# A change to a kernel

A Trainium2 kernel in Tile for eight cores. Each change is traced through the code before it is run; then its result is given, and at the end why.

## The inputs

From the reference program:

~~~python
D_MODEL = 2048
BATCH = 1
SEQ = 256
DEPTH = 2
RMS_EPS = 1e-6
GLA_WIDTH = D_MODEL // 2
GLA_HEADS = 4
GLA_KEY_WIDTH = GLA_WIDTH // 2
GLA_DK = GLA_KEY_WIDTH // GLA_HEADS
GLA_DV = GLA_WIDTH // GLA_HEADS
GLA_GATE_RANK = 16
GLA_GATE_TAU = 16.0
GLA_CHUNK = 64
GLA_SPLITS = (GLA_KEY_WIDTH, GLA_KEY_WIDTH, GLA_WIDTH, GLA_WIDTH, GLA_GATE_RANK)
GLA_COLS = sum(GLA_SPLITS)
RWKV_WIDTH = D_MODEL - GLA_WIDTH
RWKV_HEAD = 64
RWKV_HEADS = RWKV_WIDTH // RWKV_HEAD
RWKV_DECAY_LORA = max(32, int(round(1.8 * RWKV_WIDTH ** 0.5 / 32)) * 32)
RWKV_AAA_LORA = max(32, int(round(1.8 * RWKV_WIDTH ** 0.5 / 32)) * 32)
RWKV_GATE_LORA = max(32, int(round(0.6 * RWKV_WIDTH ** 0.8 / 32)) * 32)
RWKV_SPLITS = (RWKV_WIDTH, RWKV_WIDTH, RWKV_WIDTH, RWKV_DECAY_LORA, RWKV_AAA_LORA, RWKV_GATE_LORA)
RWKV_COLS = sum(RWKV_SPLITS)
RWKV_LN_EPS = RWKV_HEAD * 1e-5
MIX_IN_COLS = GLA_COLS + RWKV_COLS
MOBA_HEADS = 16
MOBA_HD = D_MODEL // MOBA_HEADS
MOBA_BLOCK = 256
~~~

The reference program's inputs, by name, type and shape, before any split over the cores:

~~~text
x: bfloat16 [1, 256, 2048]
norm_mix: bfloat16 [2, 2048]
norm_ffn: bfloat16 [2, 2048]
norm_final: bfloat16 [2048]
mix_in_w: bfloat16 [1, 2048, 6448]
gla_gate_w2: bfloat16 [1, 16, 512]
gla_gate_b: bfloat16 [1, 512]
gla_norm: bfloat16 [1, 256]
rwkv_mu: bfloat16 [1, 3360]
rwkv_w0: bfloat16 [1, 1024]
rwkv_w2: bfloat16 [1, 64, 1024]
rwkv_a0: bfloat16 [1, 1024]
rwkv_a2: bfloat16 [1, 64, 1024]
rwkv_g2: bfloat16 [1, 160, 1024]
rwkv_k_k: bfloat16 [1, 1024]
rwkv_k_a: bfloat16 [1, 1024]
rwkv_r_k: bfloat16 [1, 16, 64]
rwkv_ln_w: bfloat16 [1, 1024]
rwkv_ln_b: bfloat16 [1, 1024]
mix_out_w: bfloat16 [1, 2048, 2048]
attn_qkv_w: bfloat16 [1, 2048, 6144]
attn_out_w: bfloat16 [1, 2048, 2048]
ffn_gate_w: bfloat16 [2, 2048, 5632]
ffn_up_w: bfloat16 [2, 2048, 5632]
ffn_down_w: bfloat16 [2, 5632, 2048]
~~~

## The kernel

This version passes the check below. Parts that the changes do not touch are left out, as marked.

~~~python
import math
import numpy as np
from concourse import mybir
import concourse.bass as bass
AX = ("core_a", "core_b", "hbm")
BF = mybir.dt.bfloat16
F32 = mybir.dt.float32
U16 = mybir.dt.uint16
I32 = mybir.dt.int32
ACT = mybir.ActivationFunctionType
OP = mybir.AluOpType
XY = mybir.AxisListType
PE = mybir.EngineType.PE
ORD = {PE, mybir.EngineType.DVE, mybir.EngineType.Activation}
G8 = [list(range(8))]
KAPPA = -0.6065306597126334
K2 = 0.5 * KAPPA
SYNC = mybir.DependencyInfo(mybir.DependencyClass.Sync, mybir.DependencyReason.DATA)
NOSYNC = mybir.DependencyInfo(mybir.DependencyClass.NoSync, mybir.DependencyReason.DATA)
def input_shard_spec():
    col = (None, None, AX)
    return {
        "mix_in_w": col, "mix_out_w": col, "attn_out_w": col,
        "ffn_gate_w": col, "ffn_up_w": col, "ffn_down_w": (None, AX, None),
        "norm_ffn": (None, AX), "norm_final": (AX,),
        "rwkv_w0": (None, AX), "rwkv_a0": (None, AX), "rwkv_k_k": (None, AX), "rwkv_k_a": (None, AX),
        "rwkv_ln_w": (None, AX), "rwkv_ln_b": (None, AX), "rwkv_r_k": (None, AX, None),
        "rwkv_w2": col, "rwkv_a2": col, "rwkv_g2": col,
        "gla_gate_w2": (None, None, ("core_a", "core_b")), "gla_gate_b": (None, ("core_a", "core_b")),
        "gla_norm": (None, "hbm"),
    }
EARLY = ("dl", "twa", "sqk", "th", "km", "rn", "kn", "am", "E2", "fk", "sg")
MERGE = ("n2", "d20", "d21", "d30", "d31", "dl00", "dl01", "dl10", "dl11", "X00", "X01", "X10", "X11")
def const_tables():
# ... lines 35 to 39 left out
    def blk(b):
        return (i[:, None] // b == i[None, :] // b).astype(np.float32)
# ... lines 42 to 47 left out
    cb = np.concatenate(cols + [hm, ones, ones], 1)
    t = i[:, None]
    s = np.arange(256)[None, :]
    D = (s - (t + 128)).astype(np.float32)
    M = np.where(D <= 0, 0.0, -1e30).astype(np.float32)
# ... lines 53 to 58 left out
C_M4, C_B8, C_LEV, C_B64, C_HM, C_ONE = 0, 512, 640, 1152, 1280, 1282
def kernel(tc, ins, outs):
# ... lines 61 to 67 left out
    pid = nc.partition_id()
    V, S, T, GP = nc.vector, nc.scalar, nc.tensor, nc.gpsimd
    dma = nc.sync.dma_start
    NCB = cb_np.shape[1]
    with tc.sbuf_pool(name="wp", bufs=1) as wp, tc.sbuf_pool(name="sb", bufs=1) as sb, \
# ... lines 73 to 76 left out
        def ov(h, region, shape, dt, name):
            n = int(np.prod(shape[1:])) * (4 if dt == F32 else 2)
            o = bump.get((h, region), 6688 if region == "m" else 0)
            bump[(h, region)] = o + (n + 31) // 32 * 32
            return (mx0, mx1)[h].tile(shape, dt, name=name, offset=o)
        later_tiles = {}
        def lt(h, shape, dt, name):
            if (h, name) not in later_tiles:
                later_tiles[(h, name)] = ov(h, "l", shape, dt, f"{name}_l{h}")
            return later_tiles[(h, name)]
        def pt(name, bank):
            return psp.tile([128, 512], F32, name=name, tag=f"{bank}_{half[0]}")
        def ptb(name, bank):
            return psp.tile([128, 8, 128], BF, name=name, tag=f"{bank}_{half[0]}")
        def mm(out, lhsT, rhs, start=True, stop=True):
            return T.matmul(out, lhsT, rhs, start=start, stop=stop)
        def rsqrt_mean(y, ss, n, eps, nm):
            t = sb.tile([128, 2], F32, name="nt_" + nm)
            V.tensor_scalar(t[:, 0:1], ss, 0.5 / n, 0.5 * eps, OP.mult, OP.add)
            V.tensor_scalar(y.bitcast(I32), t[:, 0:1].bitcast(I32), -0.5, 1597463007.0 - 2.0 ** 22, OP.mult, OP.add)
            for _ in range(2):
                V.scalar_tensor_tensor(t[:, 1:2], y, t[:, 0:1], y, OP.mult, OP.mult)
                V.scalar_tensor_tensor(y, t[:, 1:2], 1.5, y, OP.subtract, OP.mult)
        g2 = nc.gpsimd.dma_start
        idt = sb.tile([128, 128], BF, name="idt")
        pr0 = sb.tile([16, 128], BF, name="pr0")
        x_sb = [sb.tile([128, 2048], BF, name=f"x_sb{h}", tag=f"t1{h}") for h in range(2)]
        wm = wp.tile([128, 16, 806], BF, name="wm", tag="w_a")
        def ld_wm(a, b):
            dma(out=wm[:, a:b, :], in_=ins["mix_in_w"][0, a * 128:b * 128, :].rearrange("(k p) c -> p k c", p=128))
        q2 = nc.scalar.dma_start
        pr = sb.tile([12, 128], BF, name="pr")
# ... lines 109 to 119 left out
        ident = idt[:]
        lw2 = sb.tile([128, 5, 128], BF, name="lw2")
        V.memset(lw2[:], 0.0)
        for r_, nm in ((6, "rwkv_w0"), (7, "rwkv_a0"), (8, "rwkv_k_k"), (9, "rwkv_k_a"), (11, "gla_gate_b")):
# ... lines 124 to 128 left out
        cb = sb.tile([128, NCB], BF, name="cb")
# ... lines 130 to 132 left out
        pr2 = sb.tile([6, 128], BF, name="pr2")
        dma(out=pr2[0:2, :], in_=ins["norm_mix"][1, bass.ds(pid * 256, 256)].rearrange("(k p) -> k p", p=128))
        dma(out=pr2[2:6, :], in_=ins["norm_ffn"][:, :].rearrange("l (k p) -> (l k) p", p=128))
        fb = sb.tile([128, 640], BF, name="fb")
# ... lines 137 to 140 left out
        def wdma(out, in_, gate=None):
            i = dma(out=out, in_=in_)
            if gate:
                tc.add_manual_dep(i.ins, pins[gate].ins.name, SYNC, reason="gate")
            if len(flight) >= 3:
                tc.add_manual_dep(i.ins, flight[-3].ins.name, SYNC, reason="throttle")
            elif flight_gate:
                tc.add_manual_dep(i.ins, flight_gate[0].ins.name, SYNC, reason="gate")
            flight.append(i)
        flight_gate = []
        wmo = wp.tile([128, 16, 256], BF, name="wmo", tag="w_o")
        wg, wu, wd = [None, None], [None, None], [None, None]
        def load_mo():
            for c in range(4):
                wdma(wmo[:, 4 * c:4 * c + 4, :], ins["mix_out_w"][0, c * 512:(c + 1) * 512, :].rearrange("(k p) c -> p k c", p=128))
        def load_gu(l):
            wg[l] = [wp.tile([128, 2, 704], BF, name=f"wg{l}{c}", tag=f"w_g{c}") for c in range(8)]
            wu[l] = [wp.tile([128, 2, 704], BF, name=f"wu{l}{c}", tag=f"w_u{c}") for c in range(8)]
            for c in range(8):
                wdma(wg[l][c][:], ins["ffn_gate_w"][l, c * 256:(c + 1) * 256, :].rearrange("(k p) c -> p k c", p=128))
                wdma(wu[l][c][:], ins["ffn_up_w"][l, c * 256:(c + 1) * 256, :].rearrange("(k p) c -> p k c", p=128))
        def load_dn(l):
            wd[l] = wp.tile([128, 6, 2048], BF, name=f"wd{l}", tag="w_a")
            for k in range(5):
                wdma(wd[l][:, k, :], ins["ffn_down_w"][l, k * 128:(k + 1) * 128, :], "qk1" if l and k == 0 else None)
            wdma(wd[l][0:64, 5, :], ins["ffn_down_w"][l, 640:704, :])
# ... lines 167 to 170 left out
        pb0 = sb.tile([128, 16], BF, name="pb0")
        V.tensor_copy(pb0[:], p0[:, 0, 0:16])
        hres = [sb.tile([128, 2, 128], F32, name=f"hres{h}") for h in range(2)]
        Pgb = wp.tile([128, 2, 8, 806], BF, name="Pgb", tag="w_p")
        Pg = [Pgb[:, h, :, :] for h in range(2)]
        xgb = sb.tile([128, 2, 16, 128], BF, name="xgb", tag="t2")
        pps, sss, pk_ = {}, {}, {}
        def x_tr(h, c):
            half[0] = h
            p = ptb(f"xt{h}{c}", f"c{c}")
            for k in range(8):
                T.transpose(p[:, k, :], x_sb[h][:, (8 * c + k) * 128:(8 * c + k + 1) * 128], ident)
            for a in (0, 4):
                k = 8 * c + a
                V.tensor_tensor(xgb[:, h, k:k + 4, :], p[:, a:a + 4, :], pb0[:, k:k + 4].unsqueeze(2).to_broadcast([128, 4, 128]), OP.mult)
        def x_ss(h):
            ss = sss[h] = sb.tile([128, 2], F32, name=f"ssx{h}")
            sq = (mx0, mx1)[h].tile([128, 2048], BF, name=f"sqx{h}", offset=2048)
            S.activation(sq[:], x_sb[h][:], ACT.Square, accum_out=ss[:, 0:1])
            rsqrt_mean(ss[:, 1:2], ss[:, 0:1], 2048, 1e-6, f"x{h}")
            half[0] = h
            pps[h] = [pt(f"pp{h}{j}", "bg"[j]) for j in range(2)]
        def proj_k(h, k):
            for j in range(2):
                i = mm(pps[h][j][:, 0:403], xgb[:, h, k, :], wm[:, k, j * 403:(j + 1) * 403], k == 0, k == 15)
                if j == 0:
                    pk_[h, k] = i
        def proj_send(h):
            ss, pp = sss[h], pps[h]
            po = (mx0, mx1)[h].tile([128, 806], BF, name=f"po{h}", offset=6144)
            S.activation(po[:, 0:403], pp[0][:, 0:403], ACT.Copy, scale=ss[:, 1:2])
            i = V.tensor_scalar(po[:, 403:806], pp[1][:, 0:403], ss[:, 1:2], None, OP.mult)
            if h == 0:
                flight_gate.append(i)
            with tc.collective(replica_groups=G8, shared_outs=[Pg[h]], sems=1, stream=f"s{h}") as cc:
                i = cc.remote_dma_broadcast_einops(Pg[h], po[:], remote_sem=cc.sems[0], repeat="R p f -> S p R f")
                cc.wait_inc(cc.sems[0], i, acquire=[Pg[h]])
        def own_x(h):
            half[0] = h
            p = ptb(f"xr{h}", "g")
            for c in range(2):
                T.transpose(p[:, c, :], x_sb[h][:, bass.ds(pid * 256 + c * 128, 128)], ident)
            S.copy(hres[h][:], p[:, 0:2, :])
            if h == 0:
                T.transpose(p[:, 2, 0:6], pr2[:, :], ident[0:6, 0:6])
                V.tensor_copy(pf[:, 0:5], p[:, 2, 0:5])
                V.tensor_copy(pf[:, 17:18], p[:, 2, 5:6])
        x_ss(0)
        x_ss(1)
        with tc.manual_schedule(engines={PE}):
# ... lines 221 to 241 left out
        pf = sb.tile([128, 28], F32, name="pf")
# ... lines 243 to 252 left out
        gc16 = sb.tile([128, 2], F32, name="gc16")
        V.memset(gc16[:, 0:1], -1.0 / 16)
        V.memset(gc16[:, 1:2], 1.0 / 16)
        rkb = sb.tile([128, 2], BF, name="rkb")
        V.tensor_scalar(rkb[:], cb[:, C_HM:C_HM + 2], pf[:, 15:16], None, OP.mult)
        ones_t = sb.tile([128, 128], F32, name="ones_t")
        V.memset(ones_t[:], 1.0)
        ones_f = ones_t[:]
        m4 = cb[:, C_M4:C_M4 + 512].bitcast(U16)
        m8 = cb[:, C_B8:C_B8 + 128].bitcast(U16)
        minc = cb[:, C_M4 + 128:C_M4 + 256].bitcast(U16)
        one_b = cb[:, C_ONE:C_ONE + 1]
        stA = {}
        trw = [sb.tile([128, 6, 132], BF, name=f"trw{h}") for h in range(2)]
        V.memset(trw[0][:, :, 0:1], 0.0)
        attm_ = [sb.tile([128, 128], BF, name=f"attm{h}") for h in range(2)]
        sc4_ = [[sb.tile([128, 4, 128], BF, name=f"sc4{h}{j}") for j in range(2)] for h in range(2)]
        nd1_ = [sb.tile([128, 2, 128], BF, name=f"nd1{h}") for h in range(2)]
        CS_ = [sb.tile([128, 129], F32, name=f"CS{h}") for h in range(2)]
        for h in range(2):
# ... lines 273 to 276 left out
            V.memset(CS_[h][:, 0:1], 0.0)
        lns, tanhs, pins, later = {}, {}, {}, []
        def mixer(h, oT):
            half[0] = h
            P = Pg[h].rearrange("p r f -> p (r f)")
            attm, sc4, nd1, CS = attm_[h], sc4_[h], nd1_[h], CS_[h]
            def w(shape, dt, nm):
                reg = "e" if nm in EARLY else "t" if nm in MERGE else "m"
                return ov(h, reg, shape, dt, f"{nm}_{h}")
            def after(pin, i):
                if h == 1:
                    tc.add_manual_dep(i.ins, pins[pin].ins.name, NOSYNC, reason="order")
            def before(k, i):
                if h == 0:
                    tc.add_manual_dep(pk_[1, k].ins, i.ins.name, NOSYNC, reason="order")
            def tanh(out, in_, **kw):
                i = S.activation(out, in_, ACT.Tanh, **kw)
                if h == 1:
                    for l in lns[0]:
                        tc.add_manual_dep(i.ins, l.ins.name, NOSYNC, reason="act table")
                tanhs.setdefault(h, []).append(i)
            def ln(out, in_, **kw):
                i = S.activation(out, in_, ACT.Ln, **kw)
                tc.add_manual_dep(i.ins, lnset.ins.name, NOSYNC, reason="act table")
                lns.setdefault(h, []).append(i)
            hd = pid // 2
            pr_ = ptb(f"prw{h}", "b")
            i = T.transpose(pr_[:, 3, :], P[:, 6160:6288], ident)
            if h == 1:
                tc.add_manual_dep(i.ins, pins["sc0"].ins.name, NOSYNC, reason="order")
            T.transpose(pr_[:, 4, :], P[:, 6288:6416], ident)
            T.transpose(pr_[:, 5, :], P[:, 6320:6448], ident)
            for j in range(3):
                before(7, T.transpose(pr_[:, j, :], P[:, bass.ds(pid * 128 + 3088 + 1024 * j, 128)], ident))
            tr = trw[h]
            if h == 1:
                V.tensor_copy(tr[:, :, 0:1], trw[0][:, :, 128:129])
            V.tensor_copy(tr[:, 3:6, 1:129], pr_[:, 3:6, :])
            S.copy(tr[:, 0:3, 1:129], pr_[:, 0:3, :])
            pg = ptb(f"pgla{h}", "g")
            T.transpose(pg[0:16, 2, :], P[:, 3072:3088], ident)
            T.transpose(pg[:, 0, :], P[:, bass.ds(hd * 128, 128)], ident)
            before(8, T.transpose(pg[:, 1, :], P[:, bass.ds(hd * 128 + 512, 128)], ident))
            lr = w([128, 6, 128], BF, "lr")
            dl = w([128, 6, 128], BF, "dl")
            V.tensor_tensor(dl[:, 3:6, :], tr[:, 3:6, 0:128], tr[:, 3:6, 1:129], OP.subtract)
            def shift(j):
                V.scalar_tensor_tensor(lr[:, j, :], dl[:, j, :], pf[:, 5 + j:6 + j], tr[:, j, 1:129], OP.mult, OP.add)
            shift(3)
            twa = w([128, 128], BF, "twa")
            tanh(twa[:], lr[:, 3, :])
            pwa = pt(f"pwa{h}", "c0")
            before(9, mm(pwa[:, 128:256], lw2[:, 1, :], lr[:, 3, :]))
            before(10, mm(pwa[:, 0:128], lw2[:, 0, :], twa[:]))
            V.tensor_tensor(dl[:, 0:3, :], tr[:, 0:3, 0:128], tr[:, 0:3, 1:129], OP.subtract)
            shift(1)
            th = w([128, 2, 128], F32, "th")
            tanh(th[:, 0, :], pwa[:, 0:128], scale=0.5, bias=pf[:, 18:19])
            tanh(th[:, 1, :], pwa[:, 128:256], scale=0.5, bias=pf[:, 19:20])
            sqk = w([128, 128], BF, "sqk")
            S.activation(sqk[:], lr[:, 1, :], ACT.Square, scale=pf[:, 13:14])
            pk = pt(f"pk{h}", "c1")
            before(12, mm(pk[:, 0:128], cb[:, C_B64:C_B64 + 128], sqk[:]))
            shift(0)
            V.tensor_tensor_scan(CS[:, 1:129], ones_f, th[:, 0, :], 0.0, OP.add, OP.add)
            km = w([128, 2], F32, "km")
            V.tensor_scalar(km[:], pf[:, 23:25], CS[:, 64:65], None, OP.mult)
            rn = w([128, 128], F32, "rn")
            V.tensor_scalar(rn[:], pk[:, 0:128], 1e-24, None, OP.max)
            shift(4)
            shift(5)
            for j in (2,):
                m_ = pf[:, 5 + j:6 + j]
                GP.tensor_scalar(lr[:, j, :], dl[:, j, :], m_, None, OP.mult)
                GP.tensor_tensor(lr[:, j, :], lr[:, j, :], tr[:, j, 1:129], OP.add)
            sg = w([128, 2, 128], F32, "sg")
            sgb = w([128, 2, 128], BF, "sgb")
            tanh(sg[:], lr[:, 4:6, :], scale=0.5)
            og = P[:, bass.ds(pid * 128 + 2048, 128)]
            gq = w([128, 128], F32, "gq")
            tanh(gq[:], og, scale=0.5)
            gl = w([16, 128], BF, "gl")
            V.tensor_copy(gl[:], pg[0:16, 2, :])
            qk_ = w([128, 2, 128], BF, "qkT")
            S.copy(qk_[:], pg[:, 0:2, :])
            pz = pt(f"pz{h}", "g")
            before(12, mm(pz[:, 0:128], lw2[0:16, 4, :], gl[:]))
            az = w([128, 128], F32, "az")
            S.activation(az[:], pz[:, 0:128], ACT.Abs, bias=pf[:, 16:17])
            S.activation(az[:], az[:], ACT.Exp, scale=-1.0)
            la = w([128, 128], F32, "la")
            V.tensor_scalar(la[:], pz[:, 0:128], pf[:, 16:17], 0.0, OP.add, OP.min)
            lnset = S.preload_act_table_set("natural_log_exp_and_others")
            for t_ in tanhs[h]:
                tc.add_manual_dep(lnset.ins, t_.ins.name, NOSYNC, reason="act table")
            ln(rn[:], rn[:], scale=2.0 ** 20)
            S.activation(rn[:], rn[:], ACT.Exp, scale=-0.5, bias=pf[:, 22:23])
            E1 = w([128, 129], F32, "E1")
            E2 = w([128, 128], F32, "E2")
            S.activation(E1[:], CS[:], ACT.Exp, scale=K2, bias=km[:, 0:1])
            S.activation(E2[:], CS[:, 1:129], ACT.Exp, scale=-K2, bias=km[:, 1:2])
            ln(az[:], az[:], bias=1.0)
            fk = w([128, 128], F32, "fk")
            S.activation(fk[:], th[:, 1, :], ACT.Identity, scale=pf[:, 20:21], bias=pf[:, 21:22])
            V.tensor_tensor(fk[:], fk[:], lr[:, 1, :], OP.mult)
            am = w([128, 128], F32, "am")
            S.activation(am[:], th[:, 1, :], ACT.Identity, scale=-0.5, bias=pf[:, 25:26])
            kn = w([128, 128], F32, "kn")
            V.scalar_tensor_tensor(kn[:], lr[:, 1, :], pf[:, 13:14], rn[:], OP.mult, OP.mult)
            V.tensor_tensor(am[:], am[:], kn[:], OP.mult)
            rk = w([128, 2, 128], BF, "rk")
            bt = w([128, 128], BF, "bt")
            kt = w([128, 128], BF, "kt")
            V.tensor_tensor(rk[:, 0, :], kn[:], E1[:, 0:128], OP.mult)
            V.tensor_tensor(bt[:], am[:], E2[:], OP.mult)
            V.tensor_tensor(rk[:, 1, :], lr[:, 0, :], E1[:, 1:129], OP.mult)
            V.tensor_tensor(kt[:], fk[:], E2[:], OP.mult)
            rkk = w([128, 128], BF, "rkk")
            GP.tensor_tensor(rkk[:], lr[:, 0, :], fk[:], OP.mult)
            psc = [pt(f"psc{h}{j}", f"c{j}") for j in range(2)]
            for j in range(2):
                q = slice(64 * j, 64 * j + 64)
                mm(psc[j][:, 256:512], bt[q, :], rk[q, :, :])
            for j in range(2):
                V.copy_predicated(nd1[:, j, :], m8, psc[j][:, 256:384])
            for j in range(2):
                q = slice(64 * j, 64 * j + 64)
                pins[f"sc{h}"] = mm(psc[j][:, 0:256], kt[q, :], rk[q, :, :])
            pn = ptb(f"pn{h}", "b")
            for j in range(2):
                T.transpose(pn[:, j, :], nd1[:, j, :], ident)
            nd0 = w([128, 2, 128], BF, "nd0")
            S.copy(nd0[:], pn[:, 0:2, :])
            p1 = w([128, 2, 2, 128], BF, "p1")
            after("oT0", GP.tensor_tensor(p1[:, :, 1, :], nd1[:], ident.unsqueeze(1).to_broadcast([128, 2, 128]), OP.add))
            V.tensor_tensor(p1[:, :, 0, :], nd0[:], ident.unsqueeze(1).to_broadcast([128, 2, 128]), OP.add)
            S.activation(sgb[:], sg[:], ACT.Identity, scale=0.5, bias=pf[:, 26:27])
            for j in range(2):
                V.copy_predicated(sc4[j][:].rearrange("p a t -> p (a t)"), m4, psc[j][:])
            lv = w([128, 2, 4, 128], BF, "lv")
            for j in range(2):
                i = GP.tensor_tensor(lv[:, j, :, :], sc4[j][:, 2, :].unsqueeze(1).to_broadcast([128, 4, 128]),
                                 cb[:, C_LEV:C_LEV + 512].rearrange("p (l t) -> p l t", l=4), OP.mult)
                after("oT0", i)
            def evac(j, dst, src):
                if h == 0 and j == 1:
                    V.tensor_copy(dst, src)
                else:
                    S.copy(dst, src)
            pa = pt(f"pa{h}", "b")
            pav = pa[:].rearrange("p (j a t) -> p j a t", j=2, a=2)
            for j in range(2):
                mm(pav[:, j, 0, :], nd1[:, j, :], nd0[:, j, :])
                mm(pav[:, j, 1, :], nd0[:, j, :], nd1[:, j, :])
            n2 = w([128, 2, 2, 128], BF, "n2")
            S.copy(n2[:], pav[:])
            def grow(name, j, d, parts, extra=None):
                p = pt(name, f"c{j}")
                v = p[:, 0:384].rearrange("p (a t) -> p a t", a=3)
                with tc.manual_schedule(engines={PE}):
                    mm(v[:, 0:2, :], ident, d, True, False)
                    for a_ in range(2):
                        mm(v[:, a_, :], parts[a_][0], parts[a_][1], False, a_ == 1)
                    if extra:
                        mm(v[:, 2, :], extra[0], extra[1])
                return v
            ds = []
            for j in range(2):
                v = grow(f"pb{h}{j}", j, p1[:, j], ((n2[:, j, 1, :], p1[:, j, 0, :]), (p1[:, j, 0, :], n2[:, j, 1, :])),
                         (n2[:, j, 0, :], n2[:, j, 1, :]))
                d = w([128, 3, 128], BF, f"d2{j}")
# ... lines 448 to 464 left out
            def solve_rhs():
                s0 = None
                if h == 1:
                    s0 = w([128, 128], BF, "s0")
                    em = w([128, 1], F32, "em")
                    S.activation(em[:], CS[:, 64:65], ACT.Exp, scale=K2)
                    V.tensor_scalar(s0[:], stA["rw"][:], em[:], None, OP.mult)
                prh = pt(f"prh{h}", "g")
                with tc.manual_schedule(engines={PE}):
                    if h == 1:
                        mm(prh[:, 0:128], rk[:, 0, :], s0[:], True, False)
                    for j in range(2):
                        v_ = slice(64 * j, 64 * j + 64)
                        mm(prh[:, v_], sc4[j][:, 0, :], vt[:, 0, v_], h == 0, h == 0 or j == 1)
                rhs = w([128, 128], BF, "rhs")
                S.copy(rhs[:], prh[:, 0:128])
                return s0, rhs
            if h == 0:
                s0, rhs = solve_rhs()
            pG = pt(f"pG{h}", "g")
            mm(pG[:, 0:128], sgb[:, 0, :], lw2[:, 2, :], True, False)
            mm(pG[:, 0:128], sgb[:, 1, :], lw2[:, 3, :], False, True)
            mm(pG[:, 128:130], rkk[:], rkb[:])
            bon = w([128, 130], F32, "bon")
            S.copy(bon[:], pG[:, 0:130])
            BB = w([128, 128], F32, "BB")
            LG = w([128, 128], F32, "LG")
            for j in range(2):
                v_ = slice(64 * j, 64 * j + 64)
                V.scalar_tensor_tensor(BB[:, v_], vt[:, 0, v_], bon[:, 128 + j:129 + j], fb[:, 128 + 64 * j:192 + 64 * j], OP.mult, OP.add)
            after("oT0", GP.tensor_tensor(BB[:], BB[:], bon[:, 0:128], OP.mult))
            after("oT0", GP.tensor_tensor(LG[:], fb[:, 0:128], bon[:, 0:128], OP.mult))
            for l in range(4):
                for j in range(2):
                    d = ds[j]
                    px = pt(f"px{h}{l}{j}", f"c{j}")
                    i = mm(px[:, 0:128], lv[:, j, l, :], d[:, 0, :])
                    if h == 1 and l == 0:
                        tc.add_manual_dep(i.ins, pins["op0"].ins.name, NOSYNC, reason="order")
                    if h == 1 and l == 1:
                        later.append(i)
                    X = w([128, 128], BF, f"X{l % 2}{j}")
                    evac(j, X[:], px[:, 0:128])
                    dn = w([128, 2, 128], BF, f"dl{l % 2}{j}")
                    if l < 3:
                        v = grow(f"py{h}{l}{j}", j, d[:, 0:2, :], ((d[:, 1, :], X[:]), (X[:], d[:, 1, :])))
                        evac(j, dn[:], v[:, 0:2, :])
                    else:
                        py = pt(f"py{h}{l}{j}", f"c{j}")
                        with tc.manual_schedule(engines={PE}):
                            mm(py[:, 0:128], ident, d[:, 1, :], True, False)
                            mm(py[:, 0:128], X[:], d[:, 1, :], False, True)
                        evac(j, dn[:, 1, :], py[:, 0:128])
                    ds[j] = dn
            if h == 1:
                s0, rhs = solve_rhs()
            pu = pt(f"pu{h}", "b")
            for j in range(2):
                v_ = slice(64 * j, 64 * j + 64)
                mm(pu[:, v_], ds[j][:, 1, :], rhs[:, v_])
            U = w([128, 128], BF, "U")
            S.copy(U[:], pu[:, 0:128])
            pY = pt(f"pY{h}", "c0")
            with tc.manual_schedule(engines={PE}):
                if h == 1:
                    mm(pY[:, 0:128], rk[:, 1, :], s0[:], True, False)
                    for j in range(2):
                        v_ = slice(64 * j, 64 * j + 64)
                        mm(pY[:, v_], sc4[j][:, 1, :], vt[:, 0, v_], False, False)
                    for j in range(2):
                        v_ = slice(64 * j, 64 * j + 64)
                        mm(pY[:, v_], sc4[j][:, 3, :], U[:, v_], False, j == 1)
                else:
                    for j in range(2):
                        v_ = slice(64 * j, 64 * j + 64)
                        mm(pY[:, v_], sc4[j][:, 1, :], vt[:, 0, v_], True, False)
                        mm(pY[:, v_], sc4[j][:, 3, :], U[:, v_], False, True)
            st = w([128, 2, 6], F32, "st")
            mv = w([128, 2, 2], F32, "mv")
            rs = w([128, 2], F32, "rs")
            yn = w([128, 128], F32, "yn")
            oc = w([128, 2, 128], BF, "oc")
# ... lines 547 to 549 left out
            for j in range(2):
                V.bn_aggr(mv[:, j, :], st[:, j, :])
            for j in range(2):
                v_ = slice(64 * j, 64 * j + 64)
                V.scalar_tensor_tensor(yn[:, v_], pY[:, v_], mv[:, j, 0:1], LG[:, v_], OP.subtract, OP.mult)
            i = S.activation(rs[:], mv[:, :, 1], ACT.Ln, bias=pf[:, 27:28])
            tc.add_manual_dep(i.ins, lnset.ins.name, NOSYNC, reason="act table")
            S.activation(rs[:], rs[:], ACT.Exp, scale=-0.5)
            for j in range(2):
                v_ = slice(64 * j, 64 * j + 64)
                lasty = V.scalar_tensor_tensor(oc[:, 1, v_], yn[:, v_], rs[:, j:j + 1], BB[:, v_], OP.mult, OP.add)
            if h == 0:
                pS = pt("pS", "c1")
                with tc.manual_schedule(engines={PE}):
                    mm(pS[:, 0:128], vt[:, 1, :], vt[:, 0, :], True, False)
                    mm(pS[:, 0:128], vt[:, 2, :], U[:], False, True)
                srw = sb.tile([128, 128], F32, name="srw")
                V.scalar_tensor_tensor(srw[:], pS[:, 0:128], E1[:, 128:129], cb[:, C_B64:C_B64 + 128], OP.mult, OP.mult)
                stA["rw"] = srw
            GP.tensor_scalar(gq[:], gq[:], 0.5, 0.5, OP.mult, OP.add)
            GP.tensor_tensor(gq[:], gq[:], og, OP.mult)
            GP.tensor_tensor(gq[:], gq[:], fb[:, 256:384], OP.mult)
            V.tensor_tensor(la[:], la[:], az[:], OP.subtract)
            gc = w([128, 128], F32, "gc")
            V.tensor_tensor_scan(gc[:], ones_f, la[:], 0.0, OP.mult, OP.add)
            gm = w([128, 2], F32, "gm")
            V.tensor_scalar(gm[:], gc16[:], gc[:, 63:64], None, OP.mult)
            gE = w([128, 2, 128], F32, "gE")
            S.activation(gE[:, 0, :], gc[:], ACT.Exp, scale=1.0 / 16, bias=gm[:, 0:1])
            S.activation(gE[:, 1, :], gc[:], ACT.Exp, scale=-1.0 / 16, bias=gm[:, 1:2])
            qt = w([128, 128], BF, "qt")
            ktl = w([128, 128], BF, "ktl")
# ... lines 582 to 592 left out
                V.tensor_scalar(gs0[:], stA["gl"][:], gem[:], None, OP.mult)
# ... lines 594 to 606 left out
            if h == 0:
# ... lines 608 to 615 left out
                sgl = sb.tile([128, 256], F32, name="sgl")
# ... lines 617 to 619 left out
            for c in range(2):
                i = T.transpose(pot[:, c, :], oc[:, c, :], ident)
                tc.add_manual_dep(i.ins, lasty.ins.name, NOSYNC, reason="order")
            pins[f"oT{h}"] = S.copy(oT[:], pot[:, 0:2, :])
        bias = sb.tile([128, 2, 256], F32, name="bias")
        def make_bias():
            cf = lt(0, [128, 512], F32, "cf")
            slo = sb.tile([128, 2], F32, name="slo")
            g2(out=cf[:], in_=cf_d[:, 0:512])
            g2(out=slo[:], in_=sl_d[bass.ds(pid, 1), :].to_broadcast([128, 2]))
            g2(out=fb[:, 384:640], in_=ins["norm_final"][:].unsqueeze(0).to_broadcast([128, 256]))
            for j in range(2):
                i = V.scalar_tensor_tensor(bias[:, j, :], cf[:, 0:256], slo[:, j:j + 1], cf[:, 256:512], OP.mult, OP.add)
                tc.add_manual_dep(i.ins, pins["ff00"].ins.name, NOSYNC, reason="order")
        def gather(h, dst, src):
            with tc.collective(replica_groups=G8, shared_outs=[dst], sems=1, stream=f"s{h}") as cc:
                i = cc.remote_dma_broadcast_einops(dst, src, remote_sem=cc.sems[0], repeat="R p f -> S p R f")
                cc.wait_inc(cc.sems[0], i, acquire=[dst])
        def a2a(h, dst, src):
            with tc.collective(replica_groups=G8, shared_outs=[dst], sems=1, stream=f"s{h}") as cc:
                i = cc.remote_dma_broadcast_einops(dst, src, remote_sem=cc.sems[0], rearrange="R p S f -> S p R f")
                cc.wait_inc(cc.sems[0], i, acquire=[dst])
        oTt = [sb.tile([128, 2, 128], BF, name=f"oT{h}") for h in range(2)]
        oAllb = sb.tile([128, 2, 8, 256], BF, name="oAllb", tag="t2")
        oAll = [oAllb[:, h, :, :] for h in range(2)]
        pay = [sb.tile([128, 258], BF, name=f"pay{h}") for h in range(2)]
        hAll = [lt(h, [128, 8, 258], BF, "hAll") for h in range(2)]
        zrt = [sb.tile([128, 8, 256], BF, name=f"zr{h}", tag=f"t1{h}") for h in range(2)]
# ... lines 648 to 650 left out
        def hi_lo(h, ss):
            V.tensor_copy(pay[h][:, 256:257], ss)
            V.tensor_tensor(pay[h][:, 257:258], ss, pay[h][:, 256:257], OP.subtract)
        def gcols(stage):
            return ((2, 3), (0, 1), (4, 17))[stage]
        phs = {}
        def sqs(h, stage):
            half[0] = h
            sqh = lt(h, [128, 256], BF, "sqh")
            g = gcols(stage)
            S.activation(sqh[:].rearrange("p (c t) -> p c t", c=2), hres[h][:], ACT.Square)
            for c in range(2):
                V.tensor_scalar(pay[h][:, c * 128:(c + 1) * 128], hres[h][:, c, :], pf[:, g[c]:g[c] + 1], None, OP.mult)
        def pss(h):
            half[0] = h
            sqh = lt(h, [128, 256], BF, "sqh")
            p = pt(f"pss{h}", "b")
            for c in range(2):
                mm(p[:, 0:1], sqh[:, c * 128:(c + 1) * 128], one_b, c == 0, c == 1)
            hi_lo(h, p[:, 0:1])
            gather(h, hAll[h][:], pay[h][:])
        def og(h):
            gather(h, oAll[h], oTt[h][:].rearrange("p c t -> p (c t)"))
        def op(h, wo, mixer_order):
            half[0] = h
            ps_ = [pt(f"pop{h}{c}", f"c{c}") for c in range(2)]
            with tc.manual_schedule(engines={PE}):
                for c in range(2):
                    for n in range(16):
                        R, cc_ = n // 2, n % 2
                        kt_ = cc_ * 8 + R if mixer_order else 2 * R + cc_
                        pins[f"op{h}"] = mm(ps_[c][:, 0:128], wo[:, kt_, c * 128:(c + 1) * 128], oAll[h][:, R, cc_ * 128:(cc_ + 1) * 128], n == 0, n == 15)
            for c in range(2):
                V.tensor_tensor(hres[h][:, c, :], ps_[c][:, 0:128], hres[h][:, c, :], OP.add)
        def rstd(h):
            half[0] = h
            r = sb.tile([128, 4], F32, name=f"r{h}")
            V.reduce_sum(r[:, 0:1], hAll[h][:, :, 256:258], axis=XY.XY)
            rsqrt_mean(r[:, 1:2], r[:, 0:1], 2048, 1e-6, f"r{h}")
            return r
        fst, rs_ = {}, {}
        def rst(h, f):
            r = rs_[h] = rstd(h)
            if f:
                V.tensor_scalar(r[:, 2:3], r[:, 1:2], 0.5, None, OP.mult)
                V.tensor_tensor(r[:, 3:4], r[:, 2:3], r[:, 1:2], OP.mult)
# ... lines 697 to 709 left out
        def silu(h, j):
            act = lt(h, [128, 704], BF, "act")
            sgt = lt(h, [128, 704], F32, "sgt")
            r = rs_[h]
            pgt, pup = fst[h]
            js = slice(j * 384, 384 + j * 320)
            nj = 384 - 64 * j
            S.activation(sgt[:, js], pgt[:, 0:nj], ACT.Tanh, scale=r[:, 2:3])
            V.scalar_tensor_tensor(sgt[:, js], sgt[:, js], 1.0, pgt[:, 0:nj], OP.add, OP.mult)
            V.scalar_tensor_tensor(act[:, js], pup[:, 0:nj], r[:, 3:4], sgt[:, js], OP.mult, OP.mult)
# ... lines 720 to 766 left out
        kT = sb.tile([128, 2, 256], BF, name="kT")
        vT = [sb.tile([128, 256], BF, name=f"vT{h}") for h in range(2)]
# ... lines 769 to 786 left out
        def pqt(h):
            half[0] = h
            qk = lt(h, [128, 512], BF, "qk")
            pq = ptb(f"pqT{h}", "b")
            for j in range(4):
                T.transpose(pq[:, j, :], qk[:, j * 128:(j + 1) * 128], ident)
            qT = lt(h, [128, 2, 128], BF, "qT")
            S.copy(qT[:], pq[:, 0:2, :])
            V.tensor_copy(kT[:, :, h * 128:(h + 1) * 128], pq[:, 2:4, :])
# ... lines 796 to 808 left out
        def soft(h):
            nk = 128 * (h + 1)
            lg, mx = lt(h, [128, 2, 256], F32, "lg"), lt(h, [128, 2], F32, "mx")
            pe_ = lt(h, [128, 2, 256], BF, "pe_")
            sm = lt(h, [128, 2], F32, "sm")
            for j in range(2):
                S.activation(pe_[:, j, 0:nk], lg[:, j, 0:nk], ACT.Exp, bias=mx[:, j:j + 1], accum_out=sm[:, j:j + 1])
            V.reciprocal(sm[:], sm[:])
            dg = lt(h, [128, 2, 128], BF, "dg")
            for j in range(2):
                V.tensor_scalar(dg[:, j, :], ident, sm[:, j:j + 1], None, OP.mult)
        def ppt(h):
            half[0] = h
            pe_ = lt(h, [128, 2, 256], BF, "pe_")
            dg = lt(h, [128, 2, 128], BF, "dg")
            pp_ = pt(f"ppt{h}", "b")[:].rearrange("p (a t) -> p a t", a=4)
            n = 0
            for j in range(2):
                for b in range(h + 1):
                    mm(pp_[:, n, :], pe_[:, j, b * 128:(b + 1) * 128], dg[:, j, :])
                    n += 1
            pT = lt(h, [128, 4, 128], BF, "pT")
            V.tensor_copy(pT[:, 0:n, :], pp_[:, 0:n, :])
        def poa(h):
            half[0] = h
            pT = lt(h, [128, 4, 128], BF, "pT")
            po = pt(f"poa{h}", "c0")
            n = 0
            with tc.manual_schedule(engines={PE}):
                for j in range(2):
                    for b in range(h + 1):
                        mm(po[:, j * 128:(j + 1) * 128], vT[b][:, j * 128:(j + 1) * 128], pT[:, n, :], b == 0, b == h)
                        n += 1
            S.copy(oTt[h][:], po[:, 0:256].rearrange("p (c t) -> p c t", c=2))
            og(h)
        hts = {}
        def fin1(h):
            half[0] = h
            hf = lt(h, [128, 256], F32, "hf")
            V.tensor_tensor(hf[:], phs[h][:, 0:256], hts[h][:].rearrange("p c t -> p (c t)"), OP.add)
            sqf = lt(h, [128, 256], BF, "sqh")
            ssf = sb.tile([128, 1], F32, name=f"ssf{h}")
            S.activation(sqf[:], hf[:], ACT.Square, accum_out=ssf[:])
            V.tensor_tensor(pay[h][:, 0:256], hf[:], fb[:, 384:640], OP.mult)
            hi_lo(h, ssf[:])
            gather(h, hAll[h][:], pay[h][:])
        def fin2(h):
            r = rstd(h)
            o = osb_
            def v(a, b):
                return o[:, h, a * 256:b * 256].rearrange("p (r f) -> p r f", r=b - a)
            S.activation(v(0, 3), hAll[h][:, 0:3, 0:256], ACT.Copy, scale=r[:, 1:2])
            V.tensor_scalar(v(3, 8), hAll[h][:, 3:8, 0:256], r[:, 1:2], None, OP.mult)
            nc.scalar.dma_start(out=outs[0][0, h * 128:(h + 1) * 128, 0:768], in_=o[:, h, 0:768])
            dma(out=outs[0][0, h * 128:(h + 1) * 128, 768:2048], in_=o[:, h, 768:2048])
        def res_tok(h):
            half[0] = h
            idf_t = lt(h, [128, 128], F32, "idf")
            V.tensor_copy(idf_t[:], ident)
            idf = idf_t[:]
            p = pt(f"prt{h}", "g")
            hb = lt(h, [128, 2, 128], F32, "htok")
            for c in range(2):
                T.transpose(p[:, c * 128:(c + 1) * 128], hres[h][:, c, :], idf)
            V.tensor_copy(hb[:], p[:, 0:256].rearrange("p (c t) -> p c t", c=2))
            hts[h] = hb
# ... lines 875 to 881 left out
        wqkv = wp.tile([128, 16, 3, 256], BF, name="wqkv", tag="w_p")
# ... lines 883 to 888 left out
        for i in later:
            tc.add_manual_dep(i.ins, pins["ff00"].ins.name, NOSYNC, reason="order")
# ... lines 891 to 893 left out
        with tc.manual_schedule(engines=ORD):
            silu(0, 1)
            op(1, wmo, True)
            wao = wp.tile([128, 16, 256], BF, name="wao", tag="w_o")
# ... lines 898 to 962 left out
            osb_ = sb.tile([128, 2, 2048], BF, name="o_sb", tag="t2")
# ... lines 964 to 992 left out
~~~

## The check

Each version is built for the chip and then run in the instruction-level simulator with its race detector on. The run must end, and the outputs must be finite and agree with the reference within bounds. A version can fail by a data race, a semaphore race, a deadlock, NaN or inf, wrong values, a read of memory that it has not written, or a refusal by the build. The simulator fills memory that was never written with NaN and refuses most reads of bytes that still belong to an earlier tile. Tile gives a tile its slot at its first write; tiles of one tag take their slots in the order in which the code first writes them, while other ready work may be reordered; a deadlock over slots is found when the kernel is built.

## Change 1, to the kernel above

~~~diff
--- before.py
+++ after.py
@@ -279,10 +279,14 @@
         def mixer(h, oT):
             half[0] = h
             P = Pg[h].rearrange("p r f -> p (r f)")
+            merge = {}
             attm, sc4, nd1, CS = attm_[h], sc4_[h], nd1_[h], CS_[h]
             def w(shape, dt, nm):
                 reg = "e" if nm in EARLY else "t" if nm in MERGE else "m"
-                return ov(h, reg, shape, dt, f"{nm}_{h}")
+                if reg == "t" and nm in merge:
+                    return merge[nm]
+                merge[nm] = ov(h, reg, shape, dt, f"{nm}_{h}")
+                return merge[nm]
             def after(pin, i):
                 if h == 1:
                     tc.add_manual_dep(i.ins, pins[pin].ins.name, NOSYNC, reason="order")
@@ -319,80 +323,79 @@
             before(8, T.transpose(pg[:, 1, :], P[:, bass.ds(hd * 128 + 512, 128)], ident))
             lr = w([128, 6, 128], BF, "lr")
             dl = w([128, 6, 128], BF, "dl")
-            V.tensor_tensor(dl[:, 3:6, :], tr[:, 3:6, 0:128], tr[:, 3:6, 1:129], OP.subtract)
+            twa = w([128, 128], BF, "twa")
+            th = w([128, 2, 128], F32, "th")
+            sqk = w([128, 128], BF, "sqk")
+            km = w([128, 2], F32, "km")
+            rn = w([128, 128], F32, "rn")
+            kn = w([128, 128], F32, "kn")
+            am = w([128, 128], F32, "am")
+            sg = w([128, 2, 128], F32, "sg")
+            sgb = w([128, 2, 128], BF, "sgb")
+            E1 = w([128, 129], F32, "E1")
+            E2 = w([128, 128], F32, "E2")
+            fk = w([128, 128], F32, "fk")
+            gq = w([128, 128], F32, "gq")
+            gl = w([16, 128], BF, "gl")
+            qk_ = w([128, 2, 128], BF, "qkT")
+            az = w([128, 128], F32, "az")
+            la = w([128, 128], F32, "la")
+            rk = w([128, 2, 128], BF, "rk")
+            bt = w([128, 128], BF, "bt")
+            kt = w([128, 128], BF, "kt")
+            pwa = pt(f"pwa{h}", "c0")
+            pk = pt(f"pk{h}", "c1")
+            pz = pt(f"pz{h}", "g")
+            og = P[:, bass.ds(pid * 128 + 2048, 128)]
             def shift(j):
                 V.scalar_tensor_tensor(lr[:, j, :], dl[:, j, :], pf[:, 5 + j:6 + j], tr[:, j, 1:129], OP.mult, OP.add)
-            shift(3)
-            twa = w([128, 128], BF, "twa")
-            tanh(twa[:], lr[:, 3, :])
-            pwa = pt(f"pwa{h}", "c0")
-            before(9, mm(pwa[:, 128:256], lw2[:, 1, :], lr[:, 3, :]))
-            before(10, mm(pwa[:, 0:128], lw2[:, 0, :], twa[:]))
-            V.tensor_tensor(dl[:, 0:3, :], tr[:, 0:3, 0:128], tr[:, 0:3, 1:129], OP.subtract)
-            shift(1)
-            th = w([128, 2, 128], F32, "th")
-            tanh(th[:, 0, :], pwa[:, 0:128], scale=0.5, bias=pf[:, 18:19])
-            tanh(th[:, 1, :], pwa[:, 128:256], scale=0.5, bias=pf[:, 19:20])
-            sqk = w([128, 128], BF, "sqk")
-            S.activation(sqk[:], lr[:, 1, :], ACT.Square, scale=pf[:, 13:14])
-            pk = pt(f"pk{h}", "c1")
-            before(12, mm(pk[:, 0:128], cb[:, C_B64:C_B64 + 128], sqk[:]))
-            shift(0)
-            V.tensor_tensor_scan(CS[:, 1:129], ones_f, th[:, 0, :], 0.0, OP.add, OP.add)
-            km = w([128, 2], F32, "km")
-            V.tensor_scalar(km[:], pf[:, 23:25], CS[:, 64:65], None, OP.mult)
-            rn = w([128, 128], F32, "rn")
-            V.tensor_scalar(rn[:], pk[:, 0:128], 1e-24, None, OP.max)
-            shift(4)
-            shift(5)
-            for j in (2,):
-                m_ = pf[:, 5 + j:6 + j]
-                GP.tensor_scalar(lr[:, j, :], dl[:, j, :], m_, None, OP.mult)
-                GP.tensor_tensor(lr[:, j, :], lr[:, j, :], tr[:, j, 1:129], OP.add)
-            sg = w([128, 2, 128], F32, "sg")
-            sgb = w([128, 2, 128], BF, "sgb")
-            tanh(sg[:], lr[:, 4:6, :], scale=0.5)
-            og = P[:, bass.ds(pid * 128 + 2048, 128)]
-            gq = w([128, 128], F32, "gq")
-            tanh(gq[:], og, scale=0.5)
-            gl = w([16, 128], BF, "gl")
-            V.tensor_copy(gl[:], pg[0:16, 2, :])
-            qk_ = w([128, 2, 128], BF, "qkT")
-            S.copy(qk_[:], pg[:, 0:2, :])
-            pz = pt(f"pz{h}", "g")
-            before(12, mm(pz[:, 0:128], lw2[0:16, 4, :], gl[:]))
-            az = w([128, 128], F32, "az")
+            with tc.manual_schedule(engines={mybir.EngineType.DVE, mybir.EngineType.Activation} if h == 0 else {mybir.EngineType.SP}):
+                V.tensor_tensor(dl[:, 3:6, :], tr[:, 3:6, 0:128], tr[:, 3:6, 1:129], OP.subtract)
+                shift(3)
+                tanh(twa[:], lr[:, 3, :])
+                before(9, mm(pwa[:, 128:256], lw2[:, 1, :], lr[:, 3, :]))
+                before(10, mm(pwa[:, 0:128], lw2[:, 0, :], twa[:]))
+                V.tensor_tensor(dl[:, 0:3, :], tr[:, 0:3, 0:128], tr[:, 0:3, 1:129], OP.subtract)
+                shift(1)
+                tanh(th[:, 0, :], pwa[:, 0:128], scale=0.5, bias=pf[:, 18:19])
+                S.activation(sqk[:], lr[:, 1, :], ACT.Square, scale=pf[:, 13:14])
+                before(12, mm(pk[:, 0:128], cb[:, C_B64:C_B64 + 128], sqk[:]))
+                tanh(th[:, 1, :], pwa[:, 128:256], scale=0.5, bias=pf[:, 19:20])
+                V.tensor_copy(gl[:], pg[0:16, 2, :])
+                mm(pz[:, 0:128], lw2[0:16, 4, :], gl[:])
+                V.tensor_tensor_scan(CS[:, 1:129], ones_f, th[:, 0, :], 0.0, OP.add, OP.add)
+                V.tensor_scalar(km[:], pf[:, 23:25], CS[:, 64:65], None, OP.mult)
+                V.tensor_scalar(kn[:], pk[:, 0:128], 1e-24, 0.5, OP.max, OP.mult)
+                V.tensor_scalar(rn[:].bitcast(I32), kn[:].bitcast(I32), -0.5, 1597463007.0 - 2.0 ** 22, OP.mult, OP.add)
+                S.activation(E1[:], CS[:], ACT.Exp, scale=K2, bias=km[:, 0:1])
+                S.activation(E2[:], CS[:, 1:129], ACT.Exp, scale=-K2, bias=km[:, 1:2])
+                S.activation(fk[:], th[:, 1, :], ACT.Identity, scale=pf[:, 20:21], bias=pf[:, 21:22])
+                for n_ in range(2):
+                    V.tensor_tensor(am[:], rn[:], rn[:], OP.mult)
+                    V.tensor_tensor(am[:], am[:], kn[:], OP.mult)
+                    V.scalar_tensor_tensor(rn[:], am[:], 1.5, rn[:], OP.subtract, OP.mult)
+                S.activation(am[:], th[:, 1, :], ACT.Identity, scale=-0.5, bias=pf[:, 25:26])
+                V.scalar_tensor_tensor(kn[:], lr[:, 1, :], pf[:, 13:14], rn[:], OP.mult, OP.mult)
+                V.tensor_tensor(rk[:, 0, :], kn[:], E1[:, 0:128], OP.mult)
+                V.tensor_tensor(am[:], am[:], kn[:], OP.mult)
+                V.tensor_tensor(bt[:], am[:], E2[:], OP.mult)
+                shift(4)
+                shift(5)
+                tanh(sg[:], lr[:, 4:6, :], scale=0.5)
+                tanh(gq[:], og, scale=0.5)
+                shift(0)
+                V.tensor_tensor(rk[:, 1, :], lr[:, 0, :], E1[:, 1:129], OP.mult)
+                V.tensor_tensor(fk[:], fk[:], lr[:, 1, :], OP.mult)
+                V.tensor_tensor(kt[:], fk[:], E2[:], OP.mult)
+                S.copy(qk_[:], pg[:, 0:2, :])
             S.activation(az[:], pz[:, 0:128], ACT.Abs, bias=pf[:, 16:17])
             S.activation(az[:], az[:], ACT.Exp, scale=-1.0)
-            la = w([128, 128], F32, "la")
             V.tensor_scalar(la[:], pz[:, 0:128], pf[:, 16:17], 0.0, OP.add, OP.min)
             lnset = S.preload_act_table_set("natural_log_exp_and_others")
             for t_ in tanhs[h]:
                 tc.add_manual_dep(lnset.ins, t_.ins.name, NOSYNC, reason="act table")
-            ln(rn[:], rn[:], scale=2.0 ** 20)
-            S.activation(rn[:], rn[:], ACT.Exp, scale=-0.5, bias=pf[:, 22:23])
-            E1 = w([128, 129], F32, "E1")
-            E2 = w([128, 128], F32, "E2")
-            S.activation(E1[:], CS[:], ACT.Exp, scale=K2, bias=km[:, 0:1])
-            S.activation(E2[:], CS[:, 1:129], ACT.Exp, scale=-K2, bias=km[:, 1:2])
             ln(az[:], az[:], bias=1.0)
-            fk = w([128, 128], F32, "fk")
-            S.activation(fk[:], th[:, 1, :], ACT.Identity, scale=pf[:, 20:21], bias=pf[:, 21:22])
-            V.tensor_tensor(fk[:], fk[:], lr[:, 1, :], OP.mult)
-            am = w([128, 128], F32, "am")
-            S.activation(am[:], th[:, 1, :], ACT.Identity, scale=-0.5, bias=pf[:, 25:26])
-            kn = w([128, 128], F32, "kn")
-            V.scalar_tensor_tensor(kn[:], lr[:, 1, :], pf[:, 13:14], rn[:], OP.mult, OP.mult)
-            V.tensor_tensor(am[:], am[:], kn[:], OP.mult)
-            rk = w([128, 2, 128], BF, "rk")
-            bt = w([128, 128], BF, "bt")
-            kt = w([128, 128], BF, "kt")
-            V.tensor_tensor(rk[:, 0, :], kn[:], E1[:, 0:128], OP.mult)
-            V.tensor_tensor(bt[:], am[:], E2[:], OP.mult)
-            V.tensor_tensor(rk[:, 1, :], lr[:, 0, :], E1[:, 1:129], OP.mult)
-            V.tensor_tensor(kt[:], fk[:], E2[:], OP.mult)
             rkk = w([128, 128], BF, "rkk")
-            GP.tensor_tensor(rkk[:], lr[:, 0, :], fk[:], OP.mult)
             psc = [pt(f"psc{h}{j}", f"c{j}") for j in range(2)]
             for j in range(2):
                 q = slice(64 * j, 64 * j + 64)
@@ -402,13 +405,21 @@
             for j in range(2):
                 q = slice(64 * j, 64 * j + 64)
                 pins[f"sc{h}"] = mm(psc[j][:, 0:256], kt[q, :], rk[q, :, :])
+            m_ = pf[:, 7:8]
+            i = GP.tensor_scalar(lr[:, 2, :], dl[:, 2, :], m_, None, OP.mult)
+            if h == 0:
+                tc.add_manual_dep(i.ins, pins["sc0"].ins.name, NOSYNC, reason="order")
+            GP.tensor_tensor(lr[:, 2, :], lr[:, 2, :], tr[:, 2, 1:129], OP.add)
+            i = GP.tensor_tensor(rkk[:], lr[:, 0, :], fk[:], OP.mult)
+            if h == 0:
+                tc.add_manual_dep(i.ins, pins["sc0"].ins.name, NOSYNC, reason="order")
             pn = ptb(f"pn{h}", "b")
             for j in range(2):
                 T.transpose(pn[:, j, :], nd1[:, j, :], ident)
             nd0 = w([128, 2, 128], BF, "nd0")
             S.copy(nd0[:], pn[:, 0:2, :])
             p1 = w([128, 2, 2, 128], BF, "p1")
-            after("oT0", GP.tensor_tensor(p1[:, :, 1, :], nd1[:], ident.unsqueeze(1).to_broadcast([128, 2, 128]), OP.add))
+            V.tensor_tensor(p1[:, :, 1, :], nd1[:], ident.unsqueeze(1).to_broadcast([128, 2, 128]), OP.add)
             V.tensor_tensor(p1[:, :, 0, :], nd0[:], ident.unsqueeze(1).to_broadcast([128, 2, 128]), OP.add)
             S.activation(sgb[:], sg[:], ACT.Identity, scale=0.5, bias=pf[:, 26:27])
             for j in range(2):
@@ -417,7 +428,7 @@
             for j in range(2):
                 i = GP.tensor_tensor(lv[:, j, :, :], sc4[j][:, 2, :].unsqueeze(1).to_broadcast([128, 4, 128]),
                                  cb[:, C_LEV:C_LEV + 512].rearrange("p (l t) -> p l t", l=4), OP.mult)
-                after("oT0", i)
+                after("op0", i)
             def evac(j, dst, src):
                 if h == 0 and j == 1:
                     V.tensor_copy(dst, src)
@@ -492,8 +503,8 @@
             for j in range(2):
                 v_ = slice(64 * j, 64 * j + 64)
                 V.scalar_tensor_tensor(BB[:, v_], vt[:, 0, v_], bon[:, 128 + j:129 + j], fb[:, 128 + 64 * j:192 + 64 * j], OP.mult, OP.add)
-            after("oT0", GP.tensor_tensor(BB[:], BB[:], bon[:, 0:128], OP.mult))
-            after("oT0", GP.tensor_tensor(LG[:], fb[:, 0:128], bon[:, 0:128], OP.mult))
+            after("op0", GP.tensor_tensor(BB[:], BB[:], bon[:, 0:128], OP.mult))
+            after("op0", GP.tensor_tensor(LG[:], fb[:, 0:128], bon[:, 0:128], OP.mult))
             for l in range(4):
                 for j in range(2):
                     d = ds[j]
@@ -552,9 +563,13 @@
             for j in range(2):
                 v_ = slice(64 * j, 64 * j + 64)
                 V.scalar_tensor_tensor(yn[:, v_], pY[:, v_], mv[:, j, 0:1], LG[:, v_], OP.subtract, OP.mult)
-            i = S.activation(rs[:], mv[:, :, 1], ACT.Ln, bias=pf[:, 27:28])
-            tc.add_manual_dep(i.ins, lnset.ins.name, NOSYNC, reason="act table")
-            S.activation(rs[:], rs[:], ACT.Exp, scale=-0.5)
+            rv = w([128, 2, 2], F32, "rv")
+            V.tensor_scalar(rv[:, 0, :], mv[:, :, 1], 0.5, 32e-5, OP.mult, OP.add)
+            V.tensor_scalar(rs[:].bitcast(I32), rv[:, 0, :].bitcast(I32), -0.5, 1597463007.0 - 2.0 ** 22, OP.mult, OP.add)
+            for n_ in range(2):
+                V.tensor_tensor(rv[:, 1, :], rs[:], rs[:], OP.mult)
+                V.tensor_tensor(rv[:, 1, :], rv[:, 1, :], rv[:, 0, :], OP.mult)
+                V.scalar_tensor_tensor(rs[:], rv[:, 1, :], 1.5, rs[:], OP.subtract, OP.mult)
             for j in range(2):
                 v_ = slice(64 * j, 64 * j + 64)
                 lasty = V.scalar_tensor_tensor(oc[:, 1, v_], yn[:, v_], rs[:, j:j + 1], BB[:, v_], OP.mult, OP.add)
~~~

### Trace

1. Diff, in order.
 - `w` gains a dict `merge`: a MERGE name asked for twice returns the same tile in mx0/mx1.
 - Tile and PSUM handles (`pwa` c0, `pk` c1, `pz` g) are taken early.
 - The gate and decay code moves into `manual_schedule` over DVE and Activation for h == 0, over SP for h == 1. `rn` becomes a bit trick with two Newton steps, `pz` loses `before(12)`, and `qk_` is copied last.
 - GpSimd `lr[:, 2]` and `rkk` move behind `psc`; h == 0 adds edges to `pins["sc0"]`.
 - `p1[:, :, 1]` moves to VectorE.
 - `lv`, `BB`, `LG`: edge `oT0` becomes `op0`.
 - `rs` is computed by Newton with a new tile `rv`.

2. Memoised MERGE tiles. X is asked for as X00, X01 (l=0), X10, X11 (l=1), X00, X01 (l=2), X10, X11 (l=3). Does l=2 destroy something live? X00 from l=0 is read by `py` of l=0 only. `dl00` (l=0) is `ds[0]` in l=1, read by `px`, `grow` of l=1. At l=2 the source is `dl10` and the target `dl00`; at l=3 the reverse. The target is never the source, and the repeat shapes agree: [128,128] and [128,2,128]. All accesses are to one handle, so Tile orders write after read. After l=3, `ds[j][:, 1, :]` is in `dl10`/`dl11`, written by `evac(j, dn[:, 1, :], ...)`. Only plane 1 is read then.

3. Regions. Does EARLY still end where "m" begins? dl 1536 + twa 256 + th 1024 + sqk 256 + km 32 + rn, kn, am, E2, fk 5·512 = 2560 + sg 1024 = 6688 bytes, which is the start of "m". The order within changes, the sum does not. MERGE shrinks: fewer X and dl tiles. n2 (1024 bytes at 0) lies over `dl`, whose last reader is now the late GpSimd `tensor_scalar`. That instruction is traced before n2 and needs `dl`, `pf` and the scheduling edge to sc0; n2's write waits for the release and nothing behind n2 feeds that reader. "m" grows by `rv`, 16 bytes rounded to 32; its pool total is not printed, and growth is small.

4. Values of `rn`. `kn` = 0.5·max(ss, 1e-24). Halving lowers the bits by 2^23, so −0.5·bits rises by 2^22, which the constant subtracts: the usual seed. Step: am = rn², am = am·kn = 0.5·x·y², rn = (am − 1.5)·rn = −y(1.5 − 0.5xy²). Two steps flip the sign twice: positive. At x = 1e-24, y = 1e12, y² = 1e24, so no overflow. The seed lines are the form of `rsqrt_mean`, with rounding of about 128 in the bit value, far below the seed error. After two steps the relative error is about 5e-6.

5. Names reused in that block. Is `kn` overwritten while needed? It holds x/2 through both trips, then `V.scalar_tensor_tensor(kn[:], lr[:, 1, :], ...)` replaces it, after the last Newton read in trace order. `am` is scratch on VectorE, then ScalarE writes it and VectorE multiplies; Tile tracks both hand-overs. `fk` is written by ScalarE, multiplied by `lr[:, 1]`, then used in `kt`. `lr[:, 0]` comes from `shift(0)` before `rk[:, 1]`; `lr[:, 4:6]` from shifts 4 and 5 before the tanh. `CS[:, 0:1]` was set to zero earlier. Every read has its writer above it.

6. PSUM bank g. `pz` has tag `g_0`, as has `pgla0`, and the mm into `pz` is traced before `S.copy(qk_[:], pg[:, 0:2, :])`. Can this lock? Assume one slot per tag. The mm must wait until the `gl` copy and the `qk_` copy have finished. Followed backwards: `qk_` is last on ScalarE's fixed list; that list needs pwa, pk, km, the shifts and the Newton result. None reads `pz`; its readers `az` and `la` stand outside the block. PE is not in the block's engine set, so other ready matmuls can pass the waiting one. The dropped `before(12)` also means that `pk_[1, 12]` no longer waits for this late matmul. No cycle.

7. The two fixed lists, h == 0. ScalarE: twa ← shift(3); th0 ← pwa ← twa; Square ← shift(1); th1; E1 ← km ← CS ← th0; E2; fk; am ← Newton; sg ← shift(5); gq; qk_. VectorE: dl, shift(3), dl, shift(1), gl, CS, km, kn ← pk ← sqk, Newton, kn, rk0 ← E1, am ← ScalarE am, bt ← E2, shifts 4, 5, 0, rk1, fk, kt. Each cross edge points to an earlier place of the other list.

8. Do the lists tie up with `proj_send(1)`, traced earlier, which waits on `pk_[1, 15]`, itself behind mm(pwa)? The question is whether a manual block also fences work outside it. The PE block shows otherwise: `pk_[1, 7]` waits on a transpose traced later and outside that block. VectorE and ScalarE work of `proj_send(1)` can then be placed after the h == 0 list. This rests on that pattern.

9. Edges to `op0`. Is the key set when mixer(1) is traced? Printed code in the same function already uses `pins["op0"]` for h == 1 at l == 0, and `px` there reads `lv`, so `lv` after op0 adds no new condition on `px`. op0 reads `oAll[0]` and `wmo`, nothing of half 1. `BB`, `LG` feed only half 1. The edge to sc0 is added after `pins["sc0"]` is set; sc0 needs `kt` and `rk`, not `lr[:, 2]` or `rkk`.

10. Tables. The Exp into E1, E2 now lies beside Tanh; the Trainium skill lists both under `exp_and_others`, and says that the load is placed before any activation that needs one. `lns[0]` still holds the `az` Ln. `lnset` waits for all tanhs of its half; half 1's tanhs wait on `lns[0]`. One direction only.

11. `rs`. 0.5·var + 32e-5 is half of var + 64e-5, and RWKV_LN_EPS is 64·1e-5 = 64e-5. Shapes: `mv[:, :, 1]`, `rv[:, 0, :]`, `rs` are all [128, 2]. Signs as in step 4. SBUF fp32 tiles on VectorE throughout.

12. Moved engines. `p1[:, :, 1]` on VectorE: SBUF inputs from partition 0, legal. GpSimd `lr[:, 2]` and `rkk` touch SBUF only. The `lr[:, 2]` readers (the `vt` lines) are left out in part, but the omitted stretch is after n2, hence after this write.

13. Weighing: the riskiest new access is the `pz` matmul against the late `qk_` copy in bank g; it closes because `az` and `la`, the only readers of `pz`, lie outside the ordered block. Second is the fence question of step 8, closed by the `before` pattern. No fault is found; the forecast is a pass.

Verdict before the run: it passes the check (chance of passing: 81 in 100).

### Result

The version passed the check.

## Why change 1 passed

A near version deadlocked:

~~~text
concourse.bass_interp.DeadlockException: Deadlock detected!
Tile py031_706 (needed by I-709, InstMatmult from kernel.py::92) is waiting for a slot of tag 'c1_0' of pool 'ps' (bufs=1); all of that tag's slots are held by px031_701.
Tile pY0_718 (needed by I-721, InstMatmult from kernel.py::92) is waiting for a slot of tag 'c0_0' of pool 'ps' (bufs=1); all of that tag's slots are held by py030_694.
Tile dl10_0_693 (needed by I-700, InstTensorCopy from kernel.py::432) is waiting for a slot of tag 'offset=8448 bytes=512 bufs=1 align_bytes=32' of pool 'mx0' (bufs=1); live tiles on the bytes of that tag's free slots: E1_0_445.
[cut]
~~~

From that version to this one:

~~~diff
--- before.py
+++ after.py
@@ -280,8 +280,12 @@
             half[0] = h
             P = Pg[h].rearrange("p r f -> p (r f)")
+            merge = {}
             attm, sc4, nd1, CS = attm_[h], sc4_[h], nd1_[h], CS_[h]
             def w(shape, dt, nm):
                 reg = "e" if nm in EARLY else "t" if nm in MERGE else "m"
-                return ov(h, reg, shape, dt, f"{nm}_{h}")
+                if reg == "t" and nm in merge:
+                    return merge[nm]
+                merge[nm] = ov(h, reg, shape, dt, f"{nm}_{h}")
+                return merge[nm]
             def after(pin, i):
                 if h == 1:
~~~

The easiest break is `ov`: "t" tiles are laid from byte 0 over the early region, and "m" starts at 6688. The message puts the l=3 `dl10_0` at offset 8448. Counting back, 8448 − 3·1536 − 256 = 3584 is where X00 starts, which agrees with n2 (1024), d20 and d21 (768 each) and 1024 for the pair d30, d31, whose shapes are not printed. Without reuse, l=2 starts at 3584 + 3072 = 6656 and runs into "m".

The reordered `w` calls place lr at 6688–8224, sgb up to 8736, E1 at 8736–9280. So `dl10_0` (8448–8960) needs E1's bytes. E1's last printed reader is `V.scalar_tensor_tensor(srw[:], pS[:, 0:128], E1[:, 128:129], ...)`, and pS needs U, which needs `ds`, which needs that dl10. Hence the message: I-700 waits on E1_0_445, py030 keeps its slot of c0_0, and pY0 waits for that slot.

`if reg == "t" and nm in merge: return merge[nm]` ends the region at 6656, below 6688. In the earlier kernel E1 came after gq, gl, qkT, az and la, at 11040; the bytes of dl10 past sgb were gq's, whose printed readers do not need `ds`. The rule is the code's and the message's.

On a chip. No chip run of this version is shown, and a pass in the simulator leaves that open.

The trace in hindsight. The forecast was right. The real risk was closed only in part: step 2 proved the memo harmless (source and target of `ds` alternate), but no step saw that the moved `E1` made it necessary. Step 3 noted "MERGE shrinks" and the 6688 sum, which recounts correctly, without placing the l=3 tiles. Step 13 called the `pz` matmul riskiest; the near run points to the region overlap instead. Steps 8 and 12 rested partly on left-out lines (the PE block, the `vt` lines), and step 6 assumed one slot per tag; the message's `bufs=1` for pool 'ps' supports that. The pass settles the fence doubt of step 8 and the pool total of step 3 for this build.

To carry over. When tile requests are reordered in hand-offset overlapping regions, add up each region's end in bytes and check that any tile it overruns that was first written before the new tile has its last reader independent of the new tile.
